# A change to a kernel

A Trainium2 kernel in raw Bass. Each change is traced through the code before it is run; then its result is given, and at the end why.

## The inputs

From the reference program:

~~~python
D_MODEL = 1024
BATCH = 1
SEQ = 256
DEPTH = 2
GRID_W = 64
CTX_LEN = 256
D_MIX = D_MODEL
HEAD_DIM = 64
CONV_CH = D_MIX // 4
CONV_K = 3
ATT_HEADS = D_MIX // 2 // HEAD_DIM
ATT_KV_HEADS = 2
ATT_GROUP = ATT_HEADS // ATT_KV_HEADS
WINDOW = 128
BLOCK = 128
GLA_HEADS = D_MIX // 4 // HEAD_DIM
GLA_DK = HEAD_DIM
GLA_DV = HEAD_DIM
GLA_RANK = 16
GLA_NORMALIZER = 16.0
GLA_CHUNK = 32
D_FF = ((8 * D_MODEL + 3 * 256 - 1) // (3 * 256)) * 256
N_MOD = 6
ROPE_BASE = 10000.0
EPS = 1e-6
COL_SIZES = (CONV_CH, CONV_CH, CONV_CH,
             ATT_HEADS * HEAD_DIM, ATT_KV_HEADS * HEAD_DIM, ATT_KV_HEADS * HEAD_DIM,
             GLA_HEADS * GLA_DK, GLA_HEADS * GLA_DK, GLA_HEADS * GLA_DV, GLA_HEADS * GLA_DV,
             2 * GLA_RANK)
N_IN = sum(COL_SIZES)
COL_SPLITS = tuple(int(v) for v in np.cumsum(COL_SIZES)[:-1])
N_MEM = 256
MLSTM_HEADS = 4
MLSTM_HEAD_DIM = D_MODEL // 16
MLSTM_WIDTH = MLSTM_HEADS * MLSTM_HEAD_DIM
MLSTM_CHUNK = 64
MLSTM_CONV = 4
def setup_inputs(seed=0):
    out = dict(first_inputs(seed))
    for name, value in second_inputs(seed + 1).items():
        if name != "x":
            out[name + "_2"] = value
    return out
def setup_inputs(seed=0):
    import zlib
    import numpy as np
    out = dict(_drawn_inputs(seed))
    spreads = {}
    factors = {'attn_sink': 3.886,
     'gla_norm_g': 3.989,
     'mlstm_b_i_2': 51.435,
     'conf_ln_b_2': 3.094,
     'norm_xattn_w_2': 3.54,
     'norm_final_w_2': 8.481,
     'mlstm_norm_w_2': 3.621}
    for name, (base, spread) in spreads.items():
        noise = np.random.default_rng([zlib.crc32(name.encode()), seed]).standard_normal(out[name].shape)
        drawn = base * np.exp(spread * noise) if base else spread * noise
        out[name] = __import__('jax').numpy.asarray(drawn.astype(out[name].dtype))
    for name, factor in factors.items():
        out[name] = (out[name] * factor).astype(out[name].dtype)
    return out
~~~

## The kernel

This version passes the check below. Parts that the changes do not touch are left out, as marked.

~~~python
from contextlib import ExitStack
import numpy as np
import concourse.bass as bass
from concourse import mybir
F32 = mybir.dt.float32
F32R = mybir.dt.float32r
U8 = mybir.dt.uint8
ALU = mybir.AluOpType
ACT = mybir.ActivationFunctionType
AX = mybir.AxisListType
P = 128
D = 1024
KT = D // P
T = 256
# ... lines 15 to 18 left out
FT = FF // P
HD = 64
N_EXP = 8
PIECE = 2048
SLOTS = 6
SPLITS = 3
# ... lines 25 to 34 left out
    at, n = {}, 0
    for layer in range(DEPTH):
# ... lines 37 to 39 left out
    for layer in range(DEPTH):
# ... lines 41 to 44 left out
        at[name, 0] = (n, n + width)
# ... lines 46 to 54 left out
LEVELS = 7
# ... lines 56 to 68 left out
    at = [n for n, kind in enumerate(kinds) if kind == "split"]
    return at[s] if s < len(at) else s - len(at) + len(kinds)
def build(nc, A, y_out):
    with ExitStack() as ctx:
# ... lines 73 to 80 left out
        xT = sb("xT", [P, KT, 2 * T])
# ... lines 82 to 90 left out
        Z = sb("Z", [P, FT * 2 * T])
        Zr = sb("Zr", [P, FT * 2 * T], F32R, over="Z")
# ... lines 93 to 109 left out
        psum = ctx.enter_context(nc.psum_tensor("psum", [P, 8, 512], F32))
        bank = [psum[:, i, :] for i in range(8)]
        Zt = Z[:, :].rearrange("p (f n) -> p f n", n=2 * T)
        hflat = hT[:, :, :].rearrange("p a b -> p (a b)")
        mixflat = mixT[:, :, :].rearrange("p a b -> p (a b)")
        def const(name, lo=0, hi=None):
            a, b = CONST[name]
            return cst[:, a + lo:(b if hi is None else a + hi)]
        def v(name, layer=0, lo=0, hi=None):
            a, b = VEC[name, layer]
            return vec[:, a + lo:(b if hi is None else a + hi)]
        sems, seen = {}, {}
        def sem(name):
            if name not in sems:
                sems[name] = ctx.enter_context(nc.semaphore(name))
            return sems[name]
        def await_next(e, name, n=1):
            k = seen[e.engine, name] = seen.get((e.engine, name), 0) + n
            e.wait_ge(sem(name), k)
        def base(e, name):
            return seen.get((e.engine, name), 0)
        def advance(e, name, n):
            seen[e.engine, name] = base(e, name) + n
        def link(e, ins):
            name = f"own_{str(e.engine).split('.')[-1]}"
            ins.then_inc(sem(name), 1)
            await_next(e, name)
# ... lines 137 to 162 left out
        def split_ahead(e, who, more=1, it=0, upto=None):
            wanted[who] = wanted.get(who, AHEAD) + more
            end = wanted[who] if upto is None else min(wanted[who], upto)
            for s in range(splits.get(who, 0), end):
                n = split_place(s)
                raw, hi, lo = ring[:, n % SLOTS, :], ring_hi[:, s % SPLITS, :], ring_lo[:, n % SLOTS, :]
                if who == "act":
                    e.wait_ge(sem(f"piece_in_{n % SLOTS}"), 16 * (n // SLOTS + 1) + it * (16 * LOOP // SLOTS))
                    if s >= SPLITS:
                        e.wait_ge(sem("piece_used"), split_place(s - SPLITS) + 1 + it * LOOP)
                    e.activation(hi, raw, ACT.Copy).then_inc(sem("piece_rounded"), 1)
                else:
                    e.wait_ge(sem("piece_rounded"), s + 1 + it * LOOP)
                    e.tensor_tensor(lo, raw, hi.bitcast(F32), ALU.subtract).then_inc(sem("piece_split"), 1)
            splits[who] = end
        def mm(pe, *args, last_of=None, **kw):
            ins = pe.matmul(*args, **kw)
            if last_of:
                ins.then_inc(sem(last_of), 1)
            elif stream["release"]:
                ins.then_inc(sem("piece_used"), 1)
                stream["release"] = False
            return ins
# ... lines 186 to 189 left out
        def pe_products(pe, groups, ready, who=None, late=None, at=range(4), inside=lambda k: None, before=lambda g: None,
                        amid=lambda g, k: None):
            counts = {"act": base(pe, "product_out_act"), "dve": base(pe, "product_out_dve")}
            ends, weights = [], []
            front = min(4, len(groups))
            def term(g, k):
                terms, rows_, n, _, _ = groups[g]
                stationary, moving = terms[k]
                if len(weights) == g:
                    weights.append(piece_slot(pe) if groups[g][4] == "new" else weights[-1])
                hi, lo = weights[g]
                for i, (w, a) in enumerate(((hi, 0), (hi, 1), (lo, 0))):
                    last = k == len(terms) - 1 and i == 2
                    mm(pe, bank[at[g % 4]][:, 0:n], stationary(w, a), moving(w, a), start=k == 0 and i == 0, stop=last,
                       last_of=f"product_in_{whose(g, who)}" if last else None)
                if k == len(terms) - 1 and (g + 1 == len(groups) or groups[g + 1][4] == "new"):
                    stream["release"] = True
            for g, group in enumerate(groups):
                w = whose(g, who)
                counts[w] += 1
                ends.append((w, counts[w]))
                if g >= 4:
                    pe.wait_ge(sem(f"product_out_{ends[g - 4][0]}"), ends[g - 4][1])
                    before(g)
                if g < front - 1:
                    continue
                for k in range(len(group[0])):
                    if g == front - 1:
                        inside(k)
                        if ready:
                            await_next(pe, ready)
                        for first in range(g):
                            term(first, k)
                    if late and g == late[0]:
                        await_next(pe, late[1])
                    amid(g, k)
                    term(g, k)
            for w, k in counts.items():
                seen[pe.engine, f"product_out_{w}"] = k
        def take_products(e, me, groups, who=None, between=lambda g: None, upto=None, at=range(4), held_back=()):
            for g, (_, rows_, n, evs, held) in enumerate(groups):
                if held == "new" and g not in held_back:
                    split_ahead(e, me, upto=upto)
                if whose(g, who) != me:
                    advance(e, f"product_out_{whose(g, who)}", 1)
                    between(g)
                    continue
                await_next(e, f"product_in_{me}")
                for ev in evs:
                    if ev[0] == "copy":
                        _, out, scale, a, b = ev
                        src = bank[at[g % 4]][0:rows_, a:b]
                        if me == "act":
                            ins = e.activation(out, src, ACT.Copy, scale=scale)
                        elif scale == 1.0:
                            ins = e.tensor_copy(out, src)
                        else:
                            ins = e.tensor_scalar(out, src, scale, None, ALU.mult)
                    elif ev[0] == "rows":
                        _, out, a, b = ev
                        ins = e.tensor_copy(out, bank[at[g % 4]][a:b, 0:n])
                    elif ev[0] == "function":
                        ins = e.activation(ev[1], bank[at[g % 4]][:, 0:n], ev[2])
                    elif ev[0] == "gated":
                        _, out, gate, count = ev
                        e.wait_ge(sem("product_out_act"), count)
                        ins = e.tensor_tensor(out, bank[at[g % 4]][:, 0:n], gate, ALU.mult)
                    else:
                        _, x, gain, a, b = ev
                        ins = e.scalar_tensor_tensor(x, bank[at[g % 4]][0:rows_, a:b], gain, x, ALU.mult, ALU.add)
                ins.then_inc(sem(f"product_out_{me}"), 1)
                between(g)
        def h(part, k, a, b):
            return (h_lo if part else a_hi)[:, k, a:b]
        def mix(part, k, a, b):
            return (mix_lo if part else a_hi)[:, k, a:b]
        def copy(out, n, scale=1.0):
            return [("copy", out, scale, 0, n)]
        def feature_major(outs, a, b, scale=1.0, rows_=P):
            res = []
            for c, out in enumerate(outs):
                terms = [((lambda w, _, k=k, c=c: w[:, k * 256 + c * P:k * 256 + (c + 1) * P]),
# ... lines 272 to 283 stand in the diff
        def pe_mean(pe, b, tiles, n0, n1, last_of="mean_square"):
            sq = base(pe, "squared")
            for k in tiles:
                if k == tiles[0]:
                    await_next(pe, "squares_by_dve")
                else:
                    pe.wait_ge(sem("squared"), sq + k + 1)
                mm(pe, bank[b][:, n0:n1], const("mean"), hT[:, k, n0:n1], start=k == tiles[0], stop=k == tiles[-1],
                   last_of=last_of if k == tiles[-1] else None)
            advance(pe, "squared", KT)
        def act_square(act, k, n0, n1, gains=None):
            ins = act.activation(hT[:, k, n0:n1], xT[:, k, n0:n1], ACT.Square)
            if gains:
                ins = act.activation(mixT[:, k, 0:T], xT[:, k, n0:n1], ACT.Square, scale=gains(k))
            ins.then_inc(sem("squared"), 1)
# ... lines 299 to 301 left out
        def dve_sum_squares(dve, k, n0, n1, last, gained=False):
            dve.wait_ge(sem("squared"), base(dve, "squared") + k + 1)
            ins = dve.tensor_tensor(hT[:, k, n0:n1], hT[:, k - 1, n0:n1], hT[:, k, n0:n1], ALU.add)
            if gained:
                ins = dve.tensor_tensor(mixT[:, k, 0:T], mixT[:, k - 1, 0:T], mixT[:, k, 0:T], ALU.add)
            if last:
                ins.then_inc(sem("squares_by_dve"), 1)
            else:
                link(dve, ins)
        def act_square_residual(n):
            def step(act, g):
                if g == 0:
                    act.preload_act_table_set("natural_log_exp_and_others")
                for k in {3: (0, 1), 5: (2, 3), 7: (4, 5, 6, 7)}.get(g, ()):
                    act.wait_ge(sem("product_out_dve"), base(act, "product_out_dve") - g + k)
# ... lines 317 to 325 left out
        def act_rms(act, b, n0, n1, tile=0):
# ... lines 327 to 329 left out
            act.activation(rs, rs, ACT.Exp, scale=-0.5).then_inc(sem("inverse_rms"), 1)
        def act_apply_tile(act, segments, k):
            await_next(act, "normed")
            for a, b, gain, shift, rs in segments:
                hi, z = a_hi[:, k, a:b], hT[:, k, a:b]
                if shift is None:
                    ins = act.activation(hi, z, ACT.Copy)
                else:
                    ins = act.activation(hi, z, ACT.Identity, bias=shift(k))
            ins.then_inc(sem("h_rounded"), 1)
# ... lines 340 to 343 left out
        def dve_rest_tile(dve, segments, k, ready):
            await_next(dve, "h_rounded")
            for a, b, gain, shift, rs in segments:
                hi, lo, z = a_hi[:, k, a:b].bitcast(F32), h_lo[:, k, a:b], hT[:, k, a:b]
# ... lines 348 to 355 left out
        def dve_apply(dve, segments):
            for k in range(KT):
                dve_norm_tile(dve, segments, k)
                if k:
                    dve_rest_tile(dve, segments, k - 1, "h_split")
            dve_rest_tile(dve, segments, KT - 1, "h_split")
# ... lines 362 to 366 left out
        def dve_later_half(dve, segment, first, ready="late_split"):
# ... lines 368 to 380 left out
        def act_last_squares(act, pre, blocks):
            for b in blocks:
                act.wait_ge(sem(pre + "_x_added"), N_EXP * 4 + b + 1)
                act.activation(hT[:, 2 * b:2 * b + 2, 0:T], xT[:, 2 * b:2 * b + 2, 0:T], ACT.Square)\
                   .then_inc(sem("last_squared"), 1)
        def act_last_norm(act):
            await_next(act, "mean_square")
            link(act, act.activation(rs_last, bank[2][:, 0:T], ACT.Ln, bias=EPS))
            act.activation(rs_last, rs_last, ACT.Exp, scale=-0.5).then_inc(sem("inverse_rms"), 1)
        gained = Z[:, 0:KT * T].rearrange("p (k n) -> p k n", k=KT)
        def dve_last_norm(dve, pre):
            dve.wait_ge(sem(pre + "_x_added"), N_EXP * 4 + 4)
# ... lines 393 to 395 left out
            await_next(dve, "inverse_rms")
# ... lines 397 to 400 left out
        def act_split_mix(act, tiles, n):
            for k in tiles:
                act.activation(a_hi[:, k, 0:n], mixT[:, k, 0:n], ACT.Copy).then_inc(sem("mix_rounded"), 1)
# ... lines 404 to 411 left out
        def hid(f, part, of=None):
# ... lines 413 to 594 left out
                    pe.wait_ge(sem("product_out_dve"), base(pe, "product_out_dve"))
# ... lines 596 to 882 left out
                dve_rest_tile(dve, [b1_segment(0, 0, 0), b1_segment(0, 0, 1)], k, "h_split")
# ... lines 884 to 897 left out
        def act_mod_heads(act, layer):
            def step(i):
# ... lines 900 to 903 left out
                if i == 5:
                    act_first_keys(act, layer, gK[1]).then_inc(sem("level_exp"), 1)
# ... lines 906 to 908 left out
        def b1_segment(layer, which, s, tile=0):
# ... lines 910 to 915 left out
        def pe_context_mean(pe):
            pe.wait_ge(sem("squared"), base(pe, "squared") + 5)
# ... lines 918 to 924 left out
        def dve_x_norm(dve, f):
            if f == X_ROOT + 1:
                await_next(dve, "inverse_rms")
# ... lines 928 to 948 left out
        def act_in_steps(act, layer):
            def step(g):
                if g in (GATES_IN + 1, GATES_IN + 2):
                    act_log_sigmoid(act, Z[:, 1024 * (g - GATES_IN - 1):1024 * (g - GATES_IN)])
                if g == TURNS + 1:
                    await_next(act, "values_turned")
                    act.activation(tok[:, :].rearrange("p (t n) -> p t n", t=4)[:, :, 0:P],
                                   bank[7].rearrange("p (t n) -> p t n", t=4), ACT.Copy).then_inc(sem("values_taken"), 1)
# ... lines 957 to 1016 left out
        gB = [Zt[:, 18 + 2 * d:20 + 2 * d, :] for d in range(2)]
        gG = mixflat[:, 1024:3072].rearrange("p (t c) -> p t c", t=4)
        from_start = Zt[:, 0:4, :]
        from_end = Zt[:, 18:22, :]
        decays = [gates_now[:, :, :], keys[:, :, :]]
        for _l in range(2, 7):
# ... lines 1023 to 1028 stand in the diff
        gQ = [from_end[:, 2:4, :], from_start[:, 0:2, :]]
        gO = psum[:, 0:2, :].rearrange("p b (u c n) -> p c (b u) n", u=2, c=2)
        gD = sc[:, 64:80].rearrange("p (d t c) -> p d t c", d=2, t=4)
        GQ, GK = Zt[:, 11:13, :], Zt[:, 13:15, :]
# ... lines 1033 to 1083 left out
        def gram(t, h):
            return bank[2 * (t % 3) + h % 2][:, (2 * (t // 3) + h // 2) * P:(2 * (t // 3) + h // 2 + 1) * P]
        def grams(t):
# ... lines 1087 to 1093 left out
        def pe_gla_levels(pe, layer):
            tiles = range(4 if layer == 0 else 2)
            rd = base(pe, "gram_read")
            for t in tiles:
# ... lines 1098 to 1101 left out
                for h in range(4):
                    r = slice((h % 2) * HD, (h % 2 + 1) * HD)
                    mm(pe, gram(t, h), GK[r, h // 2, t * P:(t + 1) * P],
                       GQ[r, h // 2, t * P:(t + 1) * P], start=True, stop=True,
                       last_of="grams" if h == 3 else None)
            nt = len(tiles)
            blocks = base(pe, "gram_blocks")
# ... lines 1109 to 1115 stand in the diff
                        pe.wait_ge(sem("gram_read"), rd + (l + 1) * nt + (1 if l < 6 else 0))
                    elif t == 0:
                        pe.wait_ge(sem("gram_read"), rd + l * nt + (nt if l < 6 else nt - 1))
                    elif l < 6:
                        pe.wait_ge(sem("gram_read"), rd + l * nt + t + 1)
# ... lines 1121 to 1139 stand in the diff
            for d in range(2):
                b = gB[d][:, :, 0:n].rearrange("p c (t m) -> p c t m", m=P)
                o = out[:, 1 - d]
                here, last, edge = ((slice(1, P), slice(0, P - 1), slice(0, 1)) if d == 0
                                    else (slice(0, P - 1), slice(1, P), slice(P - 1, P)))
# ... lines 1145 to 1162 left out
        def dve_merge(dve, layer, l, part):
            n = T if layer == 0 else P
            h = 1 << l
            nb = n // (2 * h)
            at = slice(part * n, (part + 1) * n)
            d = decays[l][:, :, part * 2 * nb:(part + 1) * 2 * nb].rearrange("p i (b u) -> p i b u", u=2)
# ... lines 1169 to 1175 stand in the diff
            for lo in range(0, P, 2 * h):
                a, b = slice(lo, lo + h), slice(lo + h, lo + 2 * h)
                for rows_, cols_ in ((a, b), (b, a)):
                    ins = act.activation(by_bank(t)[rows_, :, :, cols_], grams(t)[rows_, :, :, cols_], ACT.Copy)
            ins.then_inc(sem("gram_blocks"), 1)
        def act_gla_levels(act, layer):
# ... lines 1182 to 1192 stand in the diff
                        edge = t * P + (P - 1 if d == 0 else 0)
                        for c in range(2):
                            ins = act.activation(gK[d][:, c, t * P:(t + 1) * P], gB[d][:, c, t * P:(t + 1) * P], ACT.Exp,
# ... lines 1196 to 1204 stand in the diff
                act_gram_blocks(act, l, 1)
            advance(act, "grams", nt * (1 + LEVELS))
        def dve_levels_ahead(dve, layer):
            end = len(b1_pairs(layer)) + 1
            def step(i):
# ... lines 1210 to 1218 left out
                if i == end:
                    phase_done(dve)
                    await_next(dve, "level_exp")
                    for part in range(2):
                        dve.nop().then_inc(sem("level"), 1)
            return step
        def dve_gla_levels(dve, layer):
            n = 2 * T if layer == 0 else T
            nt = n // P
            gr = base(dve, "grams")
            own = base(dve, "gram_read")
            for l in range(LEVELS):
                mask = lvl_mask[:, l, :].unsqueeze(1).unsqueeze(1).to_broadcast([P, 2, 2, P])
                for part in range(2):
                    for t in range(part * nt // 2, (part + 1) * nt // 2):
                        dve.wait_ge(sem("grams"), gr + nt * (l + 1) + t + 1)
                        if l in BY_BLOCKS and t == 1:
                            continue
                        dve.wait_ge(sem("gram_read"), own + (nt * l + t + 1 if l < 6 else 7 * nt - 1))
                        dve.copy_predicated(by_bank(t), mask, grams(t))\
                           .then_inc(sem("gram_read"), 1)
                    dve_merge(dve, layer, l, part).then_inc(sem("level" if l < LEVELS - 1 else "keys_decayed"), 1)
# ... lines 1241 to 1260 left out
        def pe_gla_out(pe, layer):
            outs = (0, 1, 2, 3) if layer == 0 else (0, 1)
# ... lines 1263 to 1379 left out
        def out_groups(tiles, n, gains, per_piece):
            res = []
            for d in range(KT):
                c = d % per_piece
                w_ = per_piece * P
                terms = [((lambda w, _, k=k, c=c: w[:, k * w_ + c * P:k * w_ + (c + 1) * P]),
                          (lambda _, p, k=k: mix(p, k, 0, n))) for k in tiles]
                evs = [("resid", xT[:, d, s * T:(s + 1) * T], gains(d, s), s * T, (s + 1) * T) for s in range(n // T)]
                res.append((terms, P, n, evs, "new" if c == 0 else "same"))
            return res
# ... lines 1390 to 1403 left out
                pe.wait_ge(sem("squared"), sq + k + 1)
# ... lines 1405 to 1410 left out
                    pe.wait_ge(sem("squared"), sq + k + 3)
# ... lines 1412 to 1418 left out
                act.wait_ge(sem("product_out_dve"), base(act, "product_out_dve") - g + k)
# ... lines 1420 to 1426 left out
                        act.wait_ge(sem("product_out_dve"), base(act, "product_out_dve") - 7 + tile)
# ... lines 1428 to 1437 left out
                    dve_rest_tile(dve, [b1_segment(0, 1, 0)], k - 1, "h_split")
                if k == 2:
                    take_products(dve, "dve", rest, "dve", at=SPLIT_BANKS[1:])
            dve_rest_tile(dve, [b1_segment(0, 1, 0)], KT - 1, "h_split")
# ... lines 1442 to 1577 left out
                dve.wait_ge(sem("product_out_dve"), gated_outs[layer])
# ... lines 1579 to 1744 left out
                    pe.wait_ge(sem("squared"), sq + k + 1)
# ... lines 1746 to 1758 left out
            pe_products(pe, query_groups()[2 * call:2 * call + 2], None if call else "h_split", at=QUERY_BANKS[call])
# ... lines 1760 to 1769 left out
        X_BANKS, QUERY_BANKS, X_MEAN = (2, 3, 4, 5), ((0, 1), (4, 5)), 0
# ... lines 1771 to 1843 left out
        LG = sc[:, 0:16].rearrange("p (t e) -> p t e", t=2)
# ... lines 1845 to 1847 left out
        root = sc[:, 92:94]
        CMP = Z[:, 8704:8832].rearrange("p (t i j) -> p t i j", t=2, i=N_EXP)
        EQ = Z[:, 8832:8960].rearrange("p (t i j) -> p t i j", t=2, i=N_EXP)
        LOWER = Z[:, 8960:9024].rearrange("p (i j) -> p i j", i=N_EXP)
        logits = psum[:, 0:2, 0:N_EXP]
        def diagonal(k):
            return hT[:, k, T:T + P]
        POS = sc[:, 52:72].rearrange("p (t e) -> p t e", t=2)
        GT = sc[:, 72:92].rearrange("p (t e) -> p t e", t=2)
        g_tok = [mix_lo[:, at:at + 2, :].rearrange("p a b -> p (a b)") for at in (4, 6, 0, 2)]
        y_part = [Zr[:, 7680:8704], Zr[:, 6656:7680]]
        silu_b = [Z[:, 8704 + i * 256:8960 + i * 256] for i in range(2)]
        hid_tok = [Z[:, 9216 + i * 256:9472 + i * 256] for i in range(2)]
        place_t = [Zr[:, 9728 + i * 256:9984 + i * 256] for i in range(2)]
        gate_now = Z[:, 10240:10244].rearrange("p (t n) -> p t n", t=2)
        gate_slot = [Z[:, 10248 + 2 * i:10250 + 2 * i] for i in range(2)]
        select = Zr[:, 10496:11008].rearrange("p (t u n) -> p t u n", t=2, u=2)
        g_part = [a_hi[:, 4 * i:4 * i + 4, :].rearrange("p a b -> p (a b)") for i in range(2)]
        g_sums = [psum[:, 0:2, :].rearrange("p a b -> p (a b)"), psum[:, 6:8, :].rearrange("p a b -> p (a b)")]
# ... lines 1867 to 1873 stand in the diff
                    pe.wait_ge(sem("product_out_dve"), base(pe, "product_out_dve") - (KT - 1 - k))
# ... lines 1875 to 1881 stand in the diff
        def act_tokens(act, d, t):
            await_next(act, "h_turned")
            act.activation(g_tok[t][:, d * 512:(d + 1) * 512], bank[4 + 2 * t + d][:, :], ACT.Copy, scale=root[:, t:t + 1])\
               .then_inc(sem("turned_rounded"), 1)
        def dve_tokens(dve, d, t):
            await_next(dve, "turned_rounded")
# ... lines 1888 to 1921 stand in the diff
                dve.tensor_tensor(CMP[:, t], other, own, ALU.is_gt)
                dve.tensor_tensor(EQ[:, t], other, own, ALU.is_equal)
            link(dve, dve.tensor_reduce(TOP[:, :, 0], LG[:, :, :], AX.X, ALU.max))
            for t in range(2):
                ins = dve.tensor_tensor(EQ[:, t], EQ[:, t], LOWER, ALU.mult)
            dve.tensor_tensor(EX[:, :, :], LG[:, :, :], TOP[:, :, :].to_broadcast([P, 2, N_EXP]), ALU.subtract)\
# ... lines 1928 to 1931 left out
            dve.tensor_scalar(RK[:, :, :], RK[:, :, :], 1.5, None, ALU.is_lt).then_inc(sem("choices"), 1)
# ... lines 1933 to 1936 left out
            dve_places(dve, [slice(0, 1), slice(1, 2)]).then_inc(sem("e_selected"), 1)
# ... lines 1938 to 1940 left out
        def dve_first_gates(dve):
# ... lines 1942 to 1946 left out
            dve.tensor_copy(gate_now[:, :, 0:1], GT[:, :, 0:1]).then_inc(sem("first_gates"), 1)
            link(dve, dve.tensor_reduce(TOP[:, 0, :], bank[2][:, 0:N_EXP], AX.X, ALU.max))
            link(dve, dve.tensor_scalar(TOP[:, 0, :], TOP[:, 0, :], P + 0.5, None, ALU.is_gt))
            dve.tensor_copy(overflow[:, :], TOP[:, 0, :])
        def act_router(act):
            await_next(act, "logits_below_max")
            act.activation(EX[:, :, :], EX[:, :, :], ACT.Exp).then_inc(sem("logits_exp"), 1)
# ... lines 1954 to 1960 stand in the diff
                mm(pe, bank[b][:, 0:N_EXP], const("ones"), RK[:, 0, :], start=True, stop=False)
                mm(pe, bank[b][:, 0:N_EXP], const(last), RK[:, 1, :], start=False, stop=True,
                   last_of="choice_counts" if b == 2 else None)
# ... lines 1964 to 2011 left out
        def act_gather_gates(act, pre, r, i):
            act.wait_ge(sem(pre + "_gates_turned"), r + 1)
            act.activation(place_t[i], bank[3][:, 0:T], ACT.Copy)
            act.activation(gate_slot[i], bank[3][:, T:T + 2], ACT.Copy).then_inc(sem(pre + "_gates_placed"), 1)
# ... lines 2016 to 2018 left out
                    ins = dve.tensor_scalar(select[:, t, u, :], const("iota"), POS[:, t, following[u]], None,
                                            ALU.is_equal)
# ... lines 2021 to 2229 left out
        def b2_segment(name, layer):
            return (0, T, (lambda k: v(name, layer, k, k + 1)), None, mixT[:, 0, 0:T])
# ... lines 2232 to 2236 left out
            act.activation(rs_two, rs_two, ACT.Exp, scale=-0.5).then_inc(sem("inverse_rms"), 1)
# ... lines 2238 to 2262 left out
                act.activation(rs_mem, rs_mem, ACT.Exp, scale=-0.5).then_inc(sem("inverse_rms"), 1)
# ... lines 2264 to 2299 left out
        one = lambda q, s: 1.0
# ... lines 2301 to 2304 left out
        def _(sp):
# ... lines 2306 to 2310 left out
            sp.dma_start(xT[:, :, 0:T], A["xT"]).then_inc(sem("x_in"), 16)
            sp.dma_start(xT[:, :, T:2 * T], A["ctxT"]).then_inc(sem("context_in"), 16)
# ... lines 2313 to 2319 left out
            for n in range(SLOTS, 2 * SLOTS):
                sp.wait_ge(sem("piece_used"), n - SLOTS + 1)
                load(n, n % SLOTS)
                if n == SLOTS:
                    sp.dma_start(cst[:, N_FIRST:N_CONST], A["constants"][:, N_FIRST:N_CONST]).then_inc(sem("rest_in"), 16)
                    sp.dma_start(Z[:, 20 * 2 * T:20 * 2 * T + LEVELS * P], A["level_masks"]).then_inc(sem("rest_in"), 16)
# ... lines 2326 to 2343 left out
            for b in range(4):
                sp.wait_ge(sem("y_ready"), b + 1)
                tiles = slice(2 * b, 2 * b + 2)
                sp.dma_start(y_out[:, tiles, :], hT[:, tiles, 0:T]).then_inc(sem("y_stored"), 16)
            sp.wait_ge(sem("y_stored"), 64)
        @block.tensor
        def _(pe):
            for layer in range(DEPTH):
# ... lines 2352 to 2354 left out
                pe_products(pe, b1_groups(layer), "h_split", B1_WHO, late=(10, "late_split") if layer else None,
                            at=IN_BANKS, before=pe_in_steps(pe, layer),
                            inside=(lambda k: pe_context_mean(pe) if k == 3 else None) if layer
                            else lambda k: pe_first_step(pe, k))
                pe.wait_ge(sem("product_out_dve"), base(pe, "product_out_dve") - 1)
# ... lines 2360 to 2363 left out
                if layer == 0:
                    pe_products(pe, out_groups_x_first(), "mix_split", "dve", at=SPLIT_BANKS,
                                inside=lambda k: pe_head_means(pe, 0) if k == 1 else None,
                                amid=lambda g, k: pe_x_first_mean(pe) if (g, k) == (8, 5) else None)
                    pe_ffn(pe, 0, between=lambda f: pe_context_step(pe, f))
                else:
                    pe_products(pe, out_groups(range(KT), n, gate_gain(layer, 0), 2), "mix_split", "dve", at=OUT_BANKS,
                                inside=lambda k: pe_head_means(pe, layer) if k == 1 else None)
# ... lines 2372 to 2375 left out
            for layer in range(DEPTH):
                if layer == 0:
                    pe_products(pe, key_groups(0, 0), "late_split", "act", at=FILL_BANKS,
                                inside=lambda k: pe_two_means(pe) if k == 3 else None)
                else:
                    pe_products(pe, key_groups(1, 1), None, "act", at=FILL_BANKS,
                                inside=lambda k: pe_mean(pe, 4, (3, 4, 5, 6, 7), 0, T) if k == 3 else None)
                pe_products(pe, b2_groups(layer), "h_split", B2_WHO, at=B2_BANKS, before=pe_mixer(pe, layer))
                pe.wait_ge(sem("product_out_act"), base(pe, "product_out_act") - 2)
                heads_before[layer] = base(pe, "heads_out")
                pe_attention(pe, fox_pairs() + mlstm_pairs(), **pe_value_fill(pe, layer))
                pe.wait_ge(sem("neg_max"), base(pe, "neg_max"))
                pe.wait_ge(sem("scores_read"), base(pe, "scores_read"))
                pe_products(pe, out_groups(MIXER_TILES, T, one, 2), "mix_split", "dve", at=MIXER_BANKS,
                            inside=lambda k: pe_m_means(pe) if k == 2 else None)
                pe_products(pe, memory_groups(layer), None, at=X_BANKS,
                            inside=lambda k: pe_mean(pe, X_MEAN, (5, 6, 7), 0, T) if k == 2 else None)
                pe_queries(pe, 0)
                pe.wait_ge(sem("product_out_act"), base(pe, "product_out_act"))
                pe.wait_ge(sem("product_out_dve"), base(pe, "product_out_dve"))
                x_outs[layer] = base(pe, "heads_out")
                pe_attention(pe, x_pairs(layer), pe_x_between(pe))
                pe_products(pe, out_groups(range(4), T, one, 4), "mix_split", "dve")
                if layer == 0:
                    pe_products(pe, key_groups(1, 0), "late_split", "act", at=FILL_BANKS,
# ... lines 2401 to 2411 stand in the diff
                    phase_end(pe)
                    with pe.If(pe.value_load(overflow[0:1, 0:1], min_val=0, max_val=1) > 0):
                        pe_experts(pe, "o", N_EXP // 2)
                        pe_last_means(pe, "o", range(KT))
                    pe.nop()
        @block.scalar
        def _(act):
            for layer in range(DEPTH):
# ... lines 2420 to 2439 left out
                else:
                    square = act_square_residual(n)
# ... lines 2442 to 2450 left out
            for layer in range(DEPTH):
# ... lines 2452 to 2465 left out
                square = act_square_residual(T)
# ... lines 2467 to 2472 left out
                take_products(act, "act", memory_groups(layer), at=X_BANKS)
                take_queries(act, "act", 0, lambda g: act_next_mem(act, layer, g), (0,) if layer else ())
                phase_end(act)
                act_attention(act, x_pairs(layer), act_x_split(act, layer))
# ... lines 2477 to 2488 stand in the diff
                    wanted["act"] -= 1
                    take_products(act, "act", key_groups(1, 0), "act", at=FILL_BANKS)
                if layer == 0:
# ... lines 2492 to 2506 left out
        def _(dve):
            for layer in range(DEPTH):
# ... lines 2509 to 2511 left out
                else:
                    await_next(dve, "inverse_rms")
# ... lines 2514 to 2529 left out
                else:
                    total = dve_sum_residual(n)
                    take_products(dve, "dve", out_groups(range(KT), n, gate_gain(layer, 0), 2), "dve",
                                  lambda g: total(dve, g), at=OUT_BANKS)
                    await_next(dve, "inverse_rms")
# ... lines 2535 to 2540 left out
            for layer in range(DEPTH):
                split_ahead(dve, "dve", 1)
                if layer == 0:
                    dve_two_norms(dve)
                    await_next(dve, "inverse_rms")
                    dve_apply(dve, [two_segment])
                    dve_first_normed(dve)
                else:
                    await_next(dve, "inverse_rms")
# ... lines 2550 to 2556 left out
                total = dve_sum_residual(T)
# ... lines 2558 to 2560 left out
                await_next(dve, "inverse_rms")
                dve_apply(dve, [b2_segment("norm_x", layer)])
                wanted["dve"] -= 1
                take_products(dve, "dve", memory_groups(layer), at=X_BANKS)
                take_queries(dve, "dve", 0, lambda g: dve_next_mem(dve, layer, g), (0,) if layer else ())
                phase_done(dve)
                dve_attention(dve, x_pairs(layer), dve_x_between(dve))
                for g in (2, 3):
# ... lines 2569 to 2580 stand in the diff
                if layer == 0:
                    dve_ffn(dve, 3, 0, lambda q: 1.0)
                else:
                    dve_router(dve)
                    split_ahead(dve, "dve", 1)
# ... lines 2586 to 2595 left out
        def _(pool):
            for layer in range(DEPTH):
                pool_sinks(pool, b1_pairs(layer), layer * B1_PHASES // DEPTH + 1)
            pool.dma_start(xT[:, :, T:2 * T], A["memT"]).then_inc(sem("mem_in"), 16)
            pool.wait_ge(sem("keys_decayed"), 5)
            pool.dma_start(other_w[:, :, :], A["other_taps"]).then_inc(sem("taps_in"), 16)
            for layer in range(DEPTH):
                pool.wait_ge(sem("product_out_dve"), gated_outs[layer])
# ... lines 2604 to 2609 left out
def constants():
# ... lines 2611 to 2620 left out
    c["iota"] = np.tile(r + 1, (P, 1))
# ... lines 2622 to 2629 left out
    after = np.where(r[None, :] >= r[:, None], 0.0, NEG)
# ... lines 2631 to 2676 left out
    first = i["w_mod"][0][:, 0:2 * D].reshape(D, 2, KT, P).transpose(0, 2, 1, 3).reshape(D, 2 * D)
# ... lines 2678 to 2690 left out
        for _ in range(2 if l == 0 else 1):
# ... lines 2692 to 2754 left out
~~~

## The check

Each version is built for the chip and then run in the instruction-level simulator with its race detector on. The run must end, and the outputs must be finite and agree with the reference within bounds. A version can fail by a data race, a semaphore race, a deadlock, NaN or inf, wrong values, a read of memory that it has not written, or a refusal by the build. The simulator fills memory that was never written with NaN and refuses most reads of bytes that still belong to an earlier tile.

## Change 1, to the kernel above

~~~diff
--- before.py
+++ after.py
@@ -272,12 +272,12 @@
                           (lambda _, p, k=k: h(p, k, a, b))) for k in range(KT)]
                 res.append((terms, rows_, b - a, copy(out, b - a, scale), "new" if c == 0 else "same"))
             return res
-        def token_major(outs, first=0, lo=0, n=256, held="new"):
+        def token_major(outs, first=0, lo=0, n=256, held="new", of=None):
             res = []
             for i, out in enumerate(outs):
                 t0 = (first + i) * P
                 wide = 256 if lo == 0 else n
-                terms = [((lambda _, p, k=k, t0=t0: h(p, k, t0, t0 + P)),
+                terms = [((lambda _, p, k=k, t0=t0: (of or h)(p, k, t0, t0 + P)),
                           (lambda w, _, k=k: w[:, k * 256 + lo:k * 256 + lo + wide])) for k in range(KT)]
                 res.append((terms, P, wide, copy(out, n), held if i == 0 else "same"))
             return res
@@ -1023,6 +1023,7 @@
             _at = 3100 + 4 * (T - (2 * T >> (_l - 1)))
             decays.append(hflat[:, _at:_at + 4 * (2 * T >> _l)].rearrange("p (i n) -> p i n", i=4))
         gA = hflat[:, 0:2048].rearrange("p (t h n) -> p t h n", t=4, h=4)
+        keys_now = Zt[:, 4:6, :]
         gKt = Z[:, 2048:3584].rearrange("p (j n) -> p j n", j=6)
         gS = Z[:, 3584:5120].rearrange("p (i c n) -> p i c n", i=6, c=2)
         gK = [from_start[:, 2:4, :], from_end[:, 0:2, :]]
@@ -1109,7 +1110,7 @@
             for l in range(LEVELS):
                 for t in tiles:
                     if t % (nt // 2) == 0:
-                        await_next(pe, "level")
+                        await_next(pe, "level_keys" if l else "level")
                     if l == 6 and t == 1:
                         pe.wait_ge(sem("gram_blocks"), blocks + 1)
                     elif t == 3:
@@ -1121,19 +1122,31 @@
                     for h in range(4):
                         r = slice((h % 2) * HD, (h % 2 + 1) * HD)
                         at = slice(t * P, (t + 1) * P)
-                        for d in range(2):
-                            mm(pe, half_blocks(gram(t, h), l, 1 - d), gK[d][r, h // 2, at],
-                               half_blocks(gQ[d][r, h // 2, at], l, 1 - d), start=True, stop=True,
-                               last_of="grams" if (h, d) == (3, 1) else None)
+                        mm(pe, gram(t, h), (keys_now if l else GK)[r, h // 2, at], queries_now(l, t, r, h // 2), start=True, stop=True,
+                           last_of="grams" if h == 3 else None)
                 for m in in_level(layer, l):
                     pe_mod_add(pe, layer, 1, m)
+            advance(pe, "level", 4 * (LEVELS - 1))
             pe_columns_of(pe, layer, 1)
             advance(pe, "gram_read", nt * (1 + LEVELS) - 2)
             await_next(pe, "gram_blocks", 2)
             pe.wait_ge(sem("gram_read"), base(pe, "gram_read"))
         BY_BLOCKS = (5, 6)
-        def half_blocks(x, l, u):
-            return x.rearrange("p (b u h) -> p b u h", u=2, h=1 << l)[:, :, u, :]
+        def by_halves(x, l):
+            return x.rearrange("p c (b u h) -> p c b u h", u=2, h=1 << l)
+        def queries_now(l, t, r, c):
+            h = 1 << l
+            first = Zt[r, c, t * P:(t + 1) * P]
+            (step, n), _ = first.ap
+            return bass.AP(first.tensor, first.offset, [[step, n], [2 * h, P // (2 * h)], [20 * 2 * T + h, 2], [1, h]])
+        def act_level_keys(act, layer, l, part):
+            n = T if layer == 0 else P
+            at = slice(part * n, (part + 1) * n)
+            for u in range(2):
+                await_next(act, "level")
+                ins = act.activation(by_halves(keys_now[:, :, at], l)[:, :, :, u, :], by_halves(gK[u][:, :, at], l)[:, :, :, u, :],
+                                     ACT.Copy)
+            ins.then_inc(sem("level_keys"), 1)
         def dve_gate_steps(dve, layer):
             n = 2 * T if layer == 0 else T
             out = gates_now[:, :, 0:n].rearrange("p (d c) (t m) -> p d c t m", d=2, m=P)
@@ -1169,7 +1182,9 @@
             wide = [P, 4, nb, h]
             lower = from_start[:, :, at].rearrange("p i (b u h) -> p i b u h", u=2, h=h)[:, :, :, 0, :]
             upper = from_end[:, :, at].rearrange("p i (b u h) -> p i b u h", u=2, h=h)[:, :, :, 1, :]
-            dve.tensor_tensor(lower, lower, d[:, :, :, 1].unsqueeze(3).to_broadcast(wide), ALU.mult)
+            ins = dve.tensor_tensor(lower, lower, d[:, :, :, 1].unsqueeze(3).to_broadcast(wide), ALU.mult)
+            if l < LEVELS - 1:
+                ins.then_inc(sem("level"), 1)
             return dve.tensor_tensor(upper, upper, d[:, :, :, 0].unsqueeze(3).to_broadcast(wide), ALU.mult)
         def act_gram_blocks(act, l, t):
             h = 1 << l
@@ -1182,11 +1197,16 @@
             n = 2 * T if layer == 0 else T
             nt = n // P
             gr = base(act, "grams")
+            advance(act, "level", 2)
             for t in range(nt):
                 act.wait_ge(sem("grams"), gr + t + 1)
                 act.activation(by_bank(t), grams(t), ACT.Copy, scale=2.0).then_inc(sem("gram_read"), 1)
-            for tiles in ((0, 1), (2, 3)):
-                act_split_mix(act, tiles, n)
+            for part in range(2):
+                act_level_keys(act, layer, 1, part)
+            for l in (2, 3):
+                for part in range(2):
+                    act_split_mix(act, (2 * l - 4 + part,), n)
+                    act_level_keys(act, layer, l, part)
             if layer:
                 for d in range(2):
                     for t in (2, 3):
@@ -1196,9 +1216,12 @@
                                                  scale=-1.0, bias=gB[d][:, c, edge:edge + 1])
                     link(act, ins)
                     act.nop().then_inc(sem("key_exp"), 1)
-            act.wait_ge(sem("level"), 2 * LEVELS * layer + 4)
-            act_split_mix(act, (4, 5), n)
+            for part in range(2):
+                act_level_keys(act, layer, 4, part)
+                act_split_mix(act, (4 + part,), n)
             for l in BY_BLOCKS:
+                for part in range(2):
+                    act_level_keys(act, layer, l, part)
                 if l == 6:
                     act_rows_sum(act, layer, 1)
                 act.wait_ge(sem("grams"), gr + nt * (l + 1) + 2)
@@ -1867,7 +1890,9 @@
         def hid_e(f, part):
             return Zr[:, (2 * f + part) * P:(2 * f + part + 1) * P]
         def router_groups():
-            return token_major([None, None], n=N_EXP)
+            return token_major([None, None], n=N_EXP, of=unrooted)
+        def unrooted(part, k, a, b):
+            return Zr[:, part * 2048 + k * T + a:part * 2048 + k * T + b]
         def pe_turn_tokens(pe, tiles, added=True):
             for k in tiles:
                 if added:
@@ -1875,7 +1900,15 @@
                 for t in range(2):
                     mm(pe, bank[4 + 2 * t + k // 4][:, (k % 4) * P:(k % 4 + 1) * P], xT[:, k, t * P:(t + 1) * P], diagonal(k),
                        start=True, stop=True, last_of="h_turned" if k % 4 == 3 else None)
+        ROUTER_NORM = 13
+        def pe_amid_router(pe, k):
+            if k == 3:
+                pe_turn_tokens(pe, (0, 1))
+                pe_mean(pe, 2, (5, 6, 7), 0, T)
+            if k == 6:
+                pe_turn_roots(pe)
         def pe_turn_roots(pe):
+            pe.wait_ge(sem("inverse_rms"), ROUTER_NORM)
             for t in range(2):
                 mm(pe, bank[3][:, 2 * t:2 * t + 2], mixT[:, 0, t * P:(t + 1) * P], const("ident", 0, 2), start=True, stop=True,
                    last_of="roots_turned" if t else None)
@@ -1888,34 +1921,57 @@
             at = slice(d * 512, (d + 1) * 512)
             return dve.scalar_tensor_tensor(g_tok[2 + t][:, at], bank[4 + 2 * t + d][:, :], root[:, t:t + 1],
                                             g_tok[t][:, at].bitcast(F32), ALU.mult, ALU.subtract)
-        def act_router_norm(act, segment):
-            for k in range(KT):
-                act_apply_tile(act, [segment], k)
-                if k == 2:
-                    await_next(act, "roots_turned")
-                    link(act, act.activation(root, bank[3][:, 0:4].rearrange("p (t c) -> p t c", t=2)[:, :, 0], ACT.Copy))
-                    act_tokens(act, 0, 0)
-                if k == 4:
-                    act_tokens(act, 0, 1)
+        def act_unrooted(act, k):
+            act.activation(unrooted(0, k, 0, T), xT[:, k, 0:T], ACT.Copy, scale=v("norm_ffn", 1, k, k + 1))\
+               .then_inc(sem("h_rounded"), 1)
+        def dve_unrooted(dve, k):
+            await_next(dve, "h_rounded")
+            dve.scalar_tensor_tensor(unrooted(1, k, 0, T), xT[:, k, 0:T], v("norm_ffn", 1, k, k + 1),
+                                     unrooted(0, k, 0, T).bitcast(F32), ALU.mult, ALU.subtract)\
+               .then_inc(sem("h_split"), 1)
+        def act_router_squares(act, g):
+            if g == 0:
+                act.preload_act_table_set("natural_log_exp_and_others")
+            for tiles in {3: ((0, 1),), 5: ((2, 3),), 7: ((4, 5, 6, 7),)}.get(g, ()):
+                for k in tiles:
+                    act.wait_ge(sem("product_out_dve"), base(act, "product_out_dve") - g + k)
+                    act_square(act, k, 0, T)
+                for k in tiles:
+                    act_unrooted(act, k)
+        def act_turned_roots(act):
+            await_next(act, "roots_turned")
+            link(act, act.activation(root, bank[3][:, 0:4].rearrange("p (t c) -> p t c", t=2)[:, :, 0], ACT.Copy))
+            act.nop().then_inc(sem("inverse_rms"), 1)
+            for t in range(2):
+                act_tokens(act, 0, t)
+        def dve_router_cleared(dve):
+            iota = const("iota", 0, N_EXP)
+            dve.memset(y_part[0].bitcast(F32), 0.0)
+            dve.tensor_tensor(LOWER, iota.unsqueeze(1).to_broadcast([P, N_EXP, N_EXP]),
+                              iota.unsqueeze(2).to_broadcast([P, N_EXP, N_EXP]), ALU.is_lt)
+            dve.memset(gate_now[:, :, :], 0.0)
+            dve.memset(GT[:, :, :], 0.0)
+            dve.memset(POS[:, :, :], 0.0)
         def dve_router_ahead(dve, g):
-            iota = const("iota", 0, N_EXP)
-            if g in (1, 2):
-                dve.memset(y_part[g - 1].bitcast(F32), 0.0)
-            if g == 0:
-                split_ahead(dve, "dve", 1)
-            if g == 2:
-                dve.tensor_tensor(LOWER, iota.unsqueeze(1).to_broadcast([P, N_EXP, N_EXP]),
-                                  iota.unsqueeze(2).to_broadcast([P, N_EXP, N_EXP]), ALU.is_lt)
-                dve.memset(place_t[1].bitcast(F32), 0.0)
-                dve.memset(gate_now[:, :, :], 0.0)
             if g == 3:
+                dve_sum_squares(dve, 1, 0, T, False)
                 split_ahead(dve, "dve", 1)
             if g == 5:
-                dve.memset(GT[:, :, :], 0.0)
-                dve.memset(POS[:, :, :], 0.0)
+                for k in (0, 1):
+                    dve_unrooted(dve, k)
+            if g == KT - 1:
+                dve_unrooted(dve, 2)
+                for k in (2, 3, 4, 5):
+                    dve_sum_squares(dve, k, 0, T, k == 5)
+                advance(dve, "squared", KT)
+                for k in range(3, KT):
+                    dve_unrooted(dve, k)
+                dve.memset(y_part[1].bitcast(F32), 0.0)
+                dve.memset(place_t[1].bitcast(F32), 0.0)
         def dve_router(dve):
             await_next(dve, "product_in_dve", 2)
-            link(dve, dve.tensor_copy(LG[:, :, :], logits))
+            await_next(dve, "inverse_rms", 2)
+            link(dve, dve.tensor_tensor(LG[:, :, :], logits, root.unsqueeze(2).to_broadcast([P, 2, N_EXP]), ALU.mult))
             for t in range(2):
                 other = LG[:, t].unsqueeze(1).to_broadcast([P, N_EXP, N_EXP])
                 own = LG[:, t].unsqueeze(2).to_broadcast([P, N_EXP, N_EXP])
@@ -1954,7 +2010,7 @@
             for t in range(2):
                 act_tokens(act, 1, t)
         def pe_router(pe):
-            pe_turn_tokens(pe, (6, 7), False)
+            pe_turn_tokens(pe, range(2, KT), False)
             await_next(pe, "choices")
             mm(pe, bank[0][:, 0:N_EXP], const("tri"), RK[:, 0, :], start=True, stop=True)
             for b, last in ((1, "tri"), (2, "ones")):
@@ -2401,11 +2457,7 @@
                                 inside=lambda k: pe_mean(pe, 4, (5, 6, 7), 0, T) if k == 3 else None)
                     pe_ffn(pe, 3)
                 else:
-                    pe_turn_tokens(pe, (0, 1))
-                    pe_mean(pe, 2, (5, 6, 7), 0, T)
-                    pe_turn_tokens(pe, (2, 3, 4, 5))
-                    pe_products(pe, router_groups(), "h_split", "dve",
-                                inside=lambda k: pe_turn_roots(pe) if k == 1 else None)
+                    pe_products(pe, router_groups(), "h_split", "dve", inside=lambda k: pe_amid_router(pe, k))
                     pe_router(pe)
                     pe_experts(pe, "e", 0)
                     pe_last_means(pe, "e", range(4, KT))
@@ -2477,12 +2529,13 @@
                 if layer:
                     split_ahead(act, "act", 1)
                 square = act_square_residual(T)
-                take_products(act, "act", out_groups(range(4), T, one, 4), "dve", lambda g: square(act, g))
+                take_products(act, "act", out_groups(range(4), T, one, 4), "dve",
+                              lambda g: act_router_squares(act, g) if layer else square(act, g))
                 if layer == 0:
                     split_ahead(act, "act", 1)
                 act_rms(act, 2 if layer else 4, 0, T)
                 if layer:
-                    act_router_norm(act, b2_segment("norm_ffn", layer))
+                    act_turned_roots(act)
                 else:
                     act_apply(act, [b2_segment("norm_ffn", layer)])
                 if layer == 0:
@@ -2569,12 +2622,16 @@
                     dve_next_mem(dve, layer, g)
                 dve_split_mix(dve, range(4), T)
                 total = dve_sum_residual(T)
+                if layer:
+                    dve_router_cleared(dve)
+                    split_ahead(dve, "dve", 1)
                 take_products(dve, "dve", out_groups(range(4), T, one, 4), "dve",
-                              lambda g: (total(dve, g), dve_router_ahead(dve, g) if layer else None),
+                              lambda g: dve_router_ahead(dve, g) if layer else total(dve, g),
                               held_back=(0, 4) if layer else ())
                 split_ahead(dve, "dve", 1)
-                await_next(dve, "inverse_rms")
-                dve_apply(dve, [b2_segment("norm_ffn", layer)])
+                if layer == 0:
+                    await_next(dve, "inverse_rms")
+                    dve_apply(dve, [b2_segment("norm_ffn", layer)])
                 if layer == 0:
                     wanted["dve"] -= 1
                     take_products(dve, "dve", key_groups(1, 0), "act", at=FILL_BANKS)
~~~

### Trace

1. Hunks in order.
   - `token_major` gains `of`, which replaces `h` as stationary.
   - `keys_now = Zt[:, 4:6, :]` is Z[2048:3072].
   - `pe_gla_levels`: one full-width matmul per head instead of two half ones; semaphore `level_keys`; `advance(pe, "level", 24)`.
   - `queries_now`, `by_halves` and `act_level_keys` are new.
   - `dve_merge`: a second `level` increment.
   - `act_gla_levels`: key copies interleaved with `act_split_mix`; the absolute `level` wait is gone.
   - Router: `unrooted` in Zr[0:4096], roots through bank 3, tokens through banks 4 to 7, mean through bank 2; semaphores `h_rounded`, `h_split`, `squared`, `inverse_rms`.
   - `pe_router` turns tiles 2..7.
   - PE, ACT and DVE calls in the last layer change to match.

2. Do the `level` counts agree? Per layer DVE gives 2 nops. Merges l=0..5, two parts, two instructions each, give 24, so 26 in all. PE awaits two at l=0 and advances 4*6=24: 26. ACT advances 2 and awaits 2 per part for l=1..6, which is 24: 26. `level_keys`: ACT gives 12, and PE awaits one at each `t % (nt // 2) == 0` for l=1..6, which is 12. Layer 1 starts all the `level` counts from 26. Counts agree.

3. Does each `level` wait cover the bytes copied? The first merge instruction writes `from_start` (gQ[1], gK[0]) and the second `from_end` (gK[1], gQ[0]). `act_level_keys` at u=0 reads gK[0] after the first count, and at u=1 gK[1] after the second. DVE is strict FIFO, and the counts are attached to the writing instructions. From l=1 on, PE reads gQ only after `level_keys`, which ACT gives after both counts. Covered.

4. Can a merge overwrite keys still being copied, or can `keys_now` be overwritten while PE reads it? Layer 0, l=1, part 0: the merge follows `grams` for t=0 and t=1. Those matmuls follow `level_keys`, attached to ACT's last copy, so gK is free. The next ACT write of `keys_now` at l=2 part 0 waits for that merge, hence for those matmuls. At l=6, n=512, halves are 64 wide. In layer 1 a part is 128 wide and the rearrangement has b=1. The tile at t==1 in `BY_BLOCKS` skips only the copy, since `dve.wait_ge(sem("grams"), ...)` precedes `continue`. Closed.

5. Is the mathematics the same? Old direction d used output half 1-d and gQ[d]. `queries_now` starts at Zt[c], which is gQ[1], for half 0. Its pair step 20*512+h reaches Zt[20+c] in half 1, which is gQ[0]. `keys_now` holds gK[0] in half 0 and gK[1] in half 1, so each cross-half pair uses the old factors. Same-half products have new factors. They are finite, and DVE takes only masked places. `gram_blocks` copies only (a,b) and (b,a).

6. Level 0 uses GK rather than gK. A block of one position needs no key decay to its end: the merges first multiply lower gK[0] by the upper block's decay, after level 0's grams. The body of `act_first_keys` is left out, but the merge algebra requires undecayed keys there.

7. Is the operand legal? For h=1 the access is [64 partitions], [2,64], [10241,2], [1,1]; for h=64 it is [128,1], [10304,2], [1,64]. Dim 0 keeps the tensor's row step. The rest stays inside Z's row, and the steps fit the 16-bit field named in the Trainium skill's SBUF page. Its count is 128, equal to the output's columns. Output and moving operand have different dim structures; the Trainium skill does not state a shape-match rule for that, so a small build risk remains. ACT copies are [P,2,b,h], four dims.

8. Does ACT's new order deadlock? ACT gives the initial `gram_read` before any key wait. DVE merge 0 needs PE's level 0 grams, which need the nops and those reads. PE level l then needs ACT keys l, which need merge l-1. At l=5 ACT gives keys, then blocks; PE at l=6, t=1 waits for `blocks + 1`, already given before keys 6 in ACT's order. DVE's l=6 read bound 7*nt-1 is initial nt plus 5*nt plus nt-1. No cycle. Tiles 4 and 5 of `act_split_mix` now follow level counts past the old threshold of +4. In layer 1, exponentials touch t=2,3, while level keys use t=0,1.

9. Who else uses Z[2048:3072]? `gKt` covers it. Its writers are left out. A transposed-key copy would follow PE work after the levels, and PE matmuls complete in program order.

10. Router squares and products. ACT at g=3 waits start+1+k for tiles 0 and 1, squares them, then writes unrooted 0 and 1. DVE at g=3 sums tile 1; at g=5 it does unrooted 0 and 1. At g=7 it does tile 2, sums 2..5, then 3..7. ACT at g=7 waits for product 7, whose increment precedes `between(7)`, so there is no cycle. `squared` is 8, `h_rounded` 8 and 8, `h_split` 8 and 8. `normed` loses both ends. The mean reads the hT[5] running sum plus tiles 6 and 7.

11. Are router banks 0 and 1 free at the first `h_split`? Those banks last held out groups 4 and 5. The first `h_split` comes at g=5, after DVE has read both. Bank 2 waits for `squares_by_dve`, past product 7; bank 3 follows it. Interleaved accumulation groups sit in different banks, so `start` clears none of another's bits.

12. PE at k=3 waits for the squares, which DVE gives after unrooted 2 without needing h_split 3 consumed. At k=6 PE waits `inverse_rms` 13. ACT's `act_rms` gives that count before waiting on `roots_turned`, and the later nop would be one more. Some earlier increments are left out, so 13 cannot be fully recounted from the print. DVE takes 2: rms and nop. The nop follows `link`, which waits for completion of `root`.

13. Pieces. The last out piece is now released by the first router matmul instead of a token turn. ACT's split at g=4 cannot need that piece, because layer 0's later-or-equal split at g=4 completes before the piece is released. The DVE calls still total three; moving one earlier needs only ACT's own earlier roundings. No wait closes.

14. Tokens: `h_turned` comes at k=3 (t=0,1) and k=7 (t=0,1), four in all, against four `act_tokens`. ACT reads banks 4 and 6 while PE writes 5 and 7. `LG = logits * root` has one PSUM input and [P,2,8] shapes. The result equals x*gain*root times W.

15. Earlier memsets: `dve_router_cleared` writes Z[7680:8704], 8960:9024, gate_now, GT and POS before out product 0. DVE has by then finished attention and `dve_split_mix`, whose inputs come from the last heads, so PE reads feeding those heads are done. Other readers are left out.

16. Weighing: no printed line gives a fault. The riskiest new access is `keys_now` rewritten per level; it is closed by `dve.wait_ge(sem("grams"), gr + nt * (l + 1) + t + 1)` ahead of `dve_merge`. Residual risks are the constant 13, the custom access pattern and the unseen users of Z. The forecast is a pass.

Verdict before the run: it passes the check (chance of passing: 77 in 100).

### Result

The version passed the check. It also gave the right result on a Trainium2 chip.

## Why change 1 passed

A near version deadlocked:

~~~text
DeadlockException: Deadlock detected!
simulate(): machine quiescent with 49 timeline(s) still parked — deadlock:
  core 0 I-1461: parked on SemWait { wait: SyncWait { sync_type: semaphore, id: 153, ant_name: Some("gram_read"), wait_mode: sem_ge_imm, wait_value: Some(4), wait_reg: None }, receive_overhead_ns: 29 }
  core 0 I-17534: parked on SemWait { wait: SyncWait { sync_type: semaphore, id: 154, ant_name: Some("level"), wait_mode: sem_ge_imm, wait_value: Some(3), wait_reg: None }, receive_overhead_ns: 8 }
[cut]
~~~

From that version to this one:

~~~diff
--- before.py
+++ after.py
@@ -1202,7 +1202,6 @@
                 act.wait_ge(sem("grams"), gr + t + 1)
                 act.activation(by_bank(t), grams(t), ACT.Copy, scale=2.0).then_inc(sem("gram_read"), 1)
-                if t == nt // 2 - 1:
-                    act_level_keys(act, layer, 1, 0)
-            act_level_keys(act, layer, 1, 1)
+            for part in range(2):
+                act_level_keys(act, layer, 1, part)
             for l in (2, 3):
                 for part in range(2):
~~~

The easiest place to break is the start of `act_gla_levels` in layer 0. `gram(t, h)` uses bank `2 * (t % 3) + h % 2`, so tiles 0 and 3 share banks. PE therefore opens level 0 at t=0 with `rd + l * nt + (nt if l < 6 else nt - 1)`, a `gram_read` of 4: all four initial ACT reads. The loop `for t in range(nt):` makes all four before `for part in range(2): act_level_keys(act, layer, 1, part)`.

The near version called `act_level_keys(act, layer, 1, 0)` inside that loop at `t == nt // 2 - 1`, which is t=1. Only two reads had been made. ACT then wanted `level` at 3, one beyond the two nops, which is the first increment in `dve_merge`. That merge needs level 0 grams, and PE makes none before `gram_read` reaches 4. The message shows both waits: I-1461 on `gram_read` 4 (likely PE) and I-17534 on `level` 3 (likely ACT).

The rule comes from the code: on an in-order queue, a wait must not precede an increment that its own fulfilment needs. The Trainium skill gives ScalarE's queue as strict FIFO.

The trace in hindsight. The forecast was right. Step 8 decided it: "ACT gives the initial `gram_read` before any key wait". It did not name the bank shared by tiles 0 and 3, which explains the bound of 4.

Step 4 is false in "skips only the copy": the `continue` also skips that tile's `gram_read` wait and increment, hence 8*nt - 2 in the advance.

Step 13's reason, "layer 0's later-or-equal split at g=4 completes before the piece is released", follows from no printed line.

Steps 6, 9, 12, 13 and 15 lean on left-out lines. The pass settles, for the simulator, the constant 13, the piece order and the Z users; the chip run gave right results. The build accepted the operand doubted in step 7.

To carry over. When a copy that waits on another engine's result is moved among an engine's own reads, check whether that result needs reads still queued behind it. Take the count from the other engine's printed wait: the shared bank explains the 4 in layer 0, while in layer 1 the same line asks for both reads although tiles 0 and 1 share no bank.
